# A change to a kernel

A Trainium2 kernel in raw Bass. Each change is traced through the code before it is run; then its result is given, and at the end why.

## The inputs

From the reference program:

~~~python
D_MODEL = 1024
BATCH = 1
SEQ = 256
DEPTH = 2
DEC_BATCH = 8
DEC_SEQ = 16
PAST_LEN = 128
CHUNK = 64
Q_BLOCK = 128
EPS = 1e-6
N_MOD = 6
POOL_GROUPS = 4
POOL_GDIM = 64
POOL_WIDTH = POOL_GROUPS * POOL_GDIM
POOL_WINDOWS = (2, 4, 8, 16)
POOL_HIST = max(POOL_WINDOWS) - 1
GMLP_GROUPS = 4
GMLP_GDIM = 64
GMLP_WIDTH = GMLP_GROUPS * GMLP_GDIM
GMLP_CHUNK = 128
ATT_HEADS = 4
ATT_QK_DIM = 64
ATT_V_DIM = 128
ATT_QK_WIDTH = ATT_HEADS * 2 * ATT_QK_DIM
ATT_WIDTH = ATT_HEADS * ATT_V_DIM
MIX_WIDTH = POOL_WIDTH + GMLP_WIDTH + ATT_WIDTH
IN_WIDTH = POOL_WIDTH + 2 * GMLP_WIDTH + 2 * ATT_QK_WIDTH + ATT_WIDTH
SPLIT_POINTS = (POOL_WIDTH, POOL_WIDTH + GMLP_WIDTH, POOL_WIDTH + 2 * GMLP_WIDTH,
                POOL_WIDTH + 2 * GMLP_WIDTH + ATT_QK_WIDTH,
                POOL_WIDTH + 2 * GMLP_WIDTH + 2 * ATT_QK_WIDTH)
REL_BUCKETS = 32
REL_MAX_DIST = 128
PEER_HEADS = 8
PEER_NKEYS = 128
PEER_EXPERTS = PEER_NKEYS * PEER_NKEYS
PEER_HALF = 128
PEER_TOPK = 16
def setup_inputs(seed: int = 0) -> dict:
    key = jax.random.key(seed)
    ks = jax.random.split(key, 32)
    f32 = jnp.float32
    D = D_MODEL
    def nrm(k, shape, s):
        return jax.random.normal(k, shape, f32) * s
    return {
        'x_prompt': nrm(ks[0], (BATCH, SEQ, D), 1.0),
        'x_sample': nrm(ks[1], (DEC_BATCH, DEC_SEQ, D), 1.0),
        'c_prompt': nrm(ks[2], (BATCH, D), 1.0),
        'c_sample': nrm(ks[3], (DEC_BATCH, D), 1.0),
        'cache_k': nrm(ks[4], (DEPTH, DEC_BATCH, PAST_LEN, ATT_HEADS, 2 * ATT_QK_DIM), 1.0),
        'cache_v': nrm(ks[5], (DEPTH, DEC_BATCH, PAST_LEN, ATT_HEADS, ATT_V_DIM), 1.0),
        'state_pool': nrm(ks[6], (DEPTH, DEC_BATCH, POOL_HIST, POOL_WIDTH), 1.0),
        'rel_bias': nrm(ks[7], (REL_BUCKETS, ATT_HEADS), 0.2),
        'w_ada': nrm(ks[8], (DEPTH, D, N_MOD * D), 0.5 * D ** -0.5),
        'b_ada': nrm(ks[9], (DEPTH, N_MOD * D), 0.02),
        'g_norm': 1.0 + nrm(ks[10], (DEPTH, 2, D), 0.05),
        'w_in': nrm(ks[11], (DEPTH, D, IN_WIDTH), D ** -0.5),
        'w_out': nrm(ks[12], (DEPTH, MIX_WIDTH, D), MIX_WIDTH ** -0.5),
        'w_pool': nrm(ks[13], (DEPTH, POOL_GROUPS, POOL_GDIM, POOL_GDIM), POOL_GDIM ** -0.5),
        's_pool': 1.0 + nrm(ks[14], (DEPTH, POOL_WIDTH), 0.1),
        'g_gv': 1.0 + nrm(ks[15], (DEPTH, GMLP_WIDTH), 0.05),
        'w_s': nrm(ks[16], (DEPTH, GMLP_GROUPS, GMLP_CHUNK, GMLP_CHUNK), GMLP_CHUNK ** -0.5),
        'b_s': 1.0 + nrm(ks[17], (DEPTH, GMLP_GROUPS, GMLP_CHUNK), 0.1),
        'g_qk': 1.0 + nrm(ks[18], (DEPTH, 2, ATT_QK_DIM), 0.05),
        'lam_vecs': nrm(ks[19], (DEPTH, 4, ATT_QK_DIM), 0.1),
        'g_sub': 1.0 + nrm(ks[20], (DEPTH, ATT_WIDTH), 0.05),
        'w_pq': nrm(ks[21], (DEPTH, D, PEER_HEADS * PEER_QDIM), D ** -0.5),
        'sub_keys': nrm(ks[22], (DEPTH, PEER_HEADS, 2, PEER_NKEYS, PEER_HALF), PEER_HALF ** -0.5),
        'u_tab': nrm(ks[23], (DEPTH, PEER_EXPERTS, D), D ** -0.5),
        'v_tab': nrm(ks[24], (DEPTH, PEER_EXPERTS, D), PEER_HEADS ** -0.5),
    }
def setup_inputs(seed=0):
    import zlib
    import numpy as np
    out = dict(_drawn_inputs(seed))
    spreads = {}
    factors = {'s_pool': 2.756, 'lam_vecs': 5.106, 'g_sub': 4.292, 'b_s': 3.014}
    for name, (base, spread) in spreads.items():
        noise = np.random.default_rng([zlib.crc32(name.encode()), seed]).standard_normal(out[name].shape)
        drawn = base * np.exp(spread * noise) if base else spread * noise
        out[name] = __import__('jax').numpy.asarray(drawn.astype(out[name].dtype))
    for name, factor in factors.items():
        out[name] = (out[name] * factor).astype(out[name].dtype)
    return out
~~~

## The kernel

This version passes the check below. Parts that the changes do not touch are left out, as marked.

~~~python
import math
from contextlib import ExitStack
import numpy as np
import concourse.bass as bass
from concourse import mybir
F32 = mybir.dt.float32
BF16 = mybir.dt.bfloat16
U32 = mybir.dt.uint32
ALU = mybir.AluOpType
ACT = mybir.ActivationFunctionType
AX = mybir.AxisListType
DEPTH, D, P = 2, 1024, 128
SEQ, NB, NS, PAST = 256, 8, 16, 128
T = SEQ + NB * NS
KD = D // P
EPS = 1e-6
HIST = 15
SEG = HIST + NS
NMOD = 6
C9 = 1 + NB
H = 4
CHUNK = 64
PH, TOPK, NKEY = 8, 16, 128
NEG = -1e30
BUCKETS = 32
DIST = 512
UNITS = 2 * DEPTH
WIDE = (P, SEQ)
NT = tuple(WIDE[n % 2] // P for n in range(UNITS))
T0 = tuple(sum(NT[:n]) for n in range(UNITS + 1))
TILES = T0[UNITS]
PARTS_OF = (2,) + (1,) * (TILES - 1)
EP0 = tuple(sum(PARTS_OF[:t]) for t in range(TILES + 1))
LINE = (NB * SEG, HIST + SEQ)
C_ID, C_ONE, C_BLK, C_MP, C_MS, C_IOTA, C_SEL, C_CNT = 0, 128, 256, 384, 512, 640, 768, 804
C_EPS = C_CNT + 2 * SEQ + 2
C_N = C_EPS + 1
Q_BADA, Q_GN, Q_SP, Q_GQK, Q_GSUB, Q_BS, Q_GGV, Q_LAM = 0, 48, 64, 66, 68, 72, 328, 584
Q_N = Q_LAM + 256
ZN = 18
Z_ZA, Z_GV, Z_U, Z_V = 8, 10, 12, 14
ZG = [768 + P * n for n in range(8)] + [0, P, 512, 640, 256, 384] + [1792 + P * n for n in range(4)]
PARTS = (("z", ZN), ("maps", 1), ("ck", H), ("cv", H), ("out", KD), ("pq", 2 * PH))
def unit_chunks(n):
    return [(kind, i) for kind, count in PARTS if n % 2 == 0 or kind not in ("ck", "cv") for i in range(count)]
W_AT = {}
for _n in range(UNITS):
    for _kind, _i in unit_chunks(_n):
        W_AT[_n, _kind, _i] = len(W_AT)
WSLOT = KD * P + NKEY
NWR = 6
MAPS = H * P + 2 * 64
ROUNDS = (((0, 4, 3, 5), (4, 8, 7, 9)), ((0, 2, 1, 3), (2, 4, 3, 5), (4, 6, 5, 7), (6, 8, 7, 9)))
R0 = tuple(sum(len(ROUNDS[m % 2]) for m in range(n)) for n in range(UNITS + 1))
TURNS = (2, 1, 2)
TR0 = tuple(sum(TURNS[m % 3] for m in range(t)) for t in range(TILES + 1))
LBANK = (5, 6, 4)
TBANK = ((4, 6), (4,), (6, 4))
PVBANK = (5, 5, 6)
OUTS = tuple(sum((5, 4)[m % 2] for m in range(n)) for n in range(UNITS + 1))
NR = 15
QUAD = 32
NFULL = 4 * 16
NCAND = NFULL + 12 * 4
PAIRS = P // 2
LAG = 16
HEAD = 104
def rows(kind, t, a, b):
    return [(kind, t * P + i) for i in range(a, b)]
def mixed(x, y):
    return [e for pair in zip(x, y) for e in pair]
ORDER = []
for _l in range(DEPTH):
    _t = 3 * _l
    ORDER += rows("u", _t, (P - HEAD) * _l, P) + rows("v", _t, 0, HEAD) + mixed(rows("v", _t, HEAD, P), rows("u", _t + 1, 0, P - HEAD))
    ORDER += rows("u", _t + 1, P - HEAD, P) + rows("u", _t + 2, 0, LAG) + mixed(rows("u", _t + 2, LAG, P), rows("v", _t + 1, 0, P - LAG))
    ORDER += rows("v", _t + 1, P - LAG, P)
    if _l + 1 < DEPTH:
        ORDER += rows("v", _t + 2, 0, HEAD) + mixed(rows("v", _t + 2, HEAD, P), rows("u", _t + 3, 0, P - HEAD))
    else:
        ORDER += rows("v", _t + 2, 0, P)
END = len(ORDER)
AT = {e: p for p, e in enumerate(ORDER)}
TOK_AT = {AT["u", t * P]: t for t in range(TILES)}
GELU_AT = {AT["u", t * P + P - 1] + 1: t for t in range(TILES)}
WT_AT = {AT["v", t * P]: t for t in range(TILES)}
OUT_AT = {AT["v", t * P + P - 1] + 1: t for t in range(TILES)}
RES_AT = {p + (3 if t < TILES - 1 else 0): t for p, t in OUT_AT.items()}
RES_OF = {t: p for p, t in RES_AT.items()}
T_NORM, T_Z, T_MAPS, T_LG, T_TURN, T_ONORM, T_OUT, T_NORM2, T_PQ, T_EXP = 0, 1, 19, 20, 22, 24, 26, 34, 35, 51
COST = [8] + [4] * ZN + [5] + [8, 8, 10, 10, 6, 6] + [4] * KD + [8] + [5] * (2 * PH) + [6] * 16
FIRST = [0] + [7] * ZN + [6] + [9, 9, 12, 12, 8, 8] + [8] * KD + [20] + [11] * (2 * PH) + [6] * 8
LEAD = 24
SPAN = ((0, 0), (0, AT["u", T0[1] * P] - LEAD), (AT["u", 2 * P] + 1, AT["v", 2 * P] + HEAD - 16), (RES_OF[2] + 1, AT["u", T0[3] * P] - LEAD))
def tick_at(n, k):
    a, b = SPAN[n]
    last = T_EXP + 8
    if k >= last:
        t = T0[n] + 1
        return b + LEAD + (AT["u", t * P] - LEAD - b - LEAD) * (k + 1 - last) // 8
    cost = FIRST if n == 1 else COST[:last]
    return a + (b - a) * sum(cost[:k + 1]) // sum(cost)
ADA_G = DEPTH * NMOD // 2
ADA_N = ADA_G * KD
ADA_W = 4 * 512
ADA_SP = 6
ADA_BUF = 7
ADA_LATE = (45, 46, 47)
ADA_LG = (22, 23, 24, 25)
ADA_AT = {3 + 2 * i: (8 + i,) for i in range(7)}
ADA_AT |= {16: (15,), 19: range(16, 20), 20: (20, 21), 22: range(26, 33), 24: range(33, 37)}
ADA_AT |= {26 + i: (37 + i,) for i in range(8)}
SPREAD_AT = {17: 1, 22: 2, 24: 3, 30: 4}
ADA_TURN = [x // ADA_BUF - (x % ADA_BUF < ADA_SP) + 1 for x in range(ADA_N)]
FLIP_AT = {11 + f: (f,) for f in range(6)}
def build(nc, a, o):
    ctx = ExitStack()
    with ctx:
        here = [(nc.sbuf_base + 63) // 64 * 64]
        def at(name, shape, off, dt=F32):
            return nc.alloc_sbuf_tensor_at(name, [P] + shape, dt, offset=off)
        def room(size):
            here[0] += (size + 31) // 32 * 32
            return here[0] - (size + 31) // 32 * 32
        def own(name, shape, dt=F32):
            return at(name, shape, room(int(np.prod(shape)) * (2 if dt == BF16 else 4)), dt)
        cst = own("cst", [C_N])
        par = [own(f"par{l}", [Q_N]) for l in range(DEPTH)]
        xg = [own(f"x{g}", [KD, WIDE[g]]) for g in range(2)]
        hg = [own(f"h{g}", [KD, WIDE[g]]) for g in range(2)]
        mods = [own(f"mods{l}", [NMOD * KD, C9]) for l in range(DEPTH)]
        keys = (2 * P, P, 2 * P)
        bias = [own(f"bias{k}", [H, keys[k]]) for k in range(3)]
        zaE = [own(f"zaE{g}", [2, LINE[g]]) for g in range(2)]
        lam = own("lam", [4 + 128])
        st = own("st", [160])
        resid = own("resid", [P])
        iob = own("iob", [TOPK], BF16)
        eU = [own(f"eU{s}", [P], U32) for s in range(3)]
        eV = [own(f"eV{s}", [P], U32) for s in range(3)]
        adot = [own(f"adot{s}", [P]) for s in range(3)]
        gate = [own(f"gate{s}", [P]) for s in range(3)]
        eF = own("eF", [P])
        cT = own("cT", [KD, 32])
        YS = room(D * 4)
        ysb = at("ysb", [D], YS)
        wring = [own(f"wring{s}", [WSLOT]) for s in range(NWR)]
        G0 = room(NR * D * 4)
        ring = [at(f"ring{s}", [D], G0 + s * D * 4) for s in range(NR)]
        WD = room(P * QUAD * 4)
        Wd = at("Wd", [P, QUAD], WD)
        W = room(38912)
        X1, X2 = W + 16384, W + 24576
        qkT = [at(f"qkT{g}", [2 * H, WIDE[g]], W) for g in range(2)]
        vtok = [at(f"vtok{g}", [g + 1, 512], W + 8192) for g in range(2)]
        zv = [at(f"zv{g}", [g + 1, 256], W + (10240, 12288)[g]) for g in range(2)]
        zuT = [at(f"zuT{g}", [2, WIDE[g]], W + (11264, 14336)[g]) for g in range(2)]
        qpad = at("qpad", [H, NB, 2 * NS], W + 4096)
# ... lines 159 to 178 left out
        def picking(n):
            if n == 0:
                return [sc0], [cand0], [sv0], [si0]
            return sc, cand, sv, si
        def scratch(name, shape, later, first, dt=F32):
            return at(name, shape, later, dt), at(name + "_first", shape, first, dt)
# ... lines 185 to 187 left out
        tvs = scratch("tv", [PH, TOPK], X2 + 7680, WD + 15872)
        half = [PH // 2, TOPK]
        tas = at("ta", [PH, TOPK], X2 + 6656, U32), at("ta_first", half, WD + 10240, U32)
        tbs = at("tb", [PH, TOPK], X2 + 7168, U32), at("tb_first", half, WD + 10496, U32)
        tafs = at("taf", [PH, TOPK], W + 32768, BF16), at("taf_first", half, WD + 10752, BF16)
        tbfs = at("tbf", [PH, TOPK], W + 33024, BF16), at("tbf_first", half, WD + 10880, BF16)
        tifs = at("tif", [PH, TOPK], W + 34816, BF16), at("tif_first", half, WD + 11008, BF16)
        belows = at("below", [PH, TOPK], W + 35072, BF16), at("below_first", half, WD + 11136, BF16)
        picks = [(at(f"pick{j}", [P], W + 33792 + 512 * j), at(f"pick_first{j}", [P // 2], WD + 11264 + 256 * j)) for j in range(2)]
        sifs = scratch("sif", [2 * PH, TOPK], W + 33280, WD + 11776, BF16)
        wada = [at(f"wada{s}", [ADA_W], (WD, WD + 8192, G0 + 28672, G0 + 36864, G0 + 45056, G0 + 53248, G0 + 10240)[s]) for s in range(ADA_BUF)]
        brev = [at(f"brev{k}", [H, keys[k]], G0 + (0, 4096, 6144)[k]) for k in range(3)]
        flip = at("flip", [2, P], G0 + 18432)
        oneh = at("oneh", [DIST], G0 + 19456)
        line = at("line", [DIST], G0 + 21504)
        relb = at("relb", [H], G0 + 23552)
        mpart = [at(f"mpart{s}", [512], YS + s * 2048) for s in range(2)]
        assert here[0] <= nc.sbuf_usable_end, (here[0], nc.sbuf_usable_end)
        ps = ctx.enter_context(nc.psum_tensor("ps", [P, 8, 512], F32))
        line_d = nc.dram_tensor("bias_line", (H, DIST), F32, kind="Internal").ap()
        def sem(name):
            return ctx.enter_context(nc.semaphore(name))
        def sems(name, n):
            return [sem(f"{name}{s}") for s in range(n)]
        ld_first, ld_const, ld_x, ld_hist, ld_bias, st_line, st_out = (sem(n) for n in ("ld_first", "ld_const", "ld_x", "ld_hist", "ld_bias", "st_line", "st_out"))
        ld_ada, ld_adp, ld_w, ld_r = sems("ld_ada", ADA_SP), sems("ld_adp", ADA_BUF), sems("ld_w", NWR), sems("ld_r", NR)
        silu_done, adm_pe, adm_ev, ada_tr, mods_done = (sem(n) for n in ("silu_done", "adm_pe", "adm_ev", "ada_tr", "mods_done"))
        flip_pe, flip_ev, line_pe, line_ev, bias_init, bias_done = (
            sem(n) for n in ("flip_pe", "flip_ev", "line_pe", "line_ev", "bias_init", "bias_done"))
        dve_chain = sem("dve_chain")
        sq_done, ss_pe, ms_done, rt_done, h_done, x_done = (
# ... lines 219 to 231 left out
        tvs_done, texp_done, eu_done, ef_pe, ev_done, sel_done = (
            sem(n) for n in ("tvs_done", "texp_done", "eu_done", "ef_pe", "ev_done", "sel_done"))
        htok_pe, u_dot, gelu_done, w_done, w_pe, wd_zero, wd_done = (
            sem(n) for n in ("htok_pe", "u_dot", "gelu_done", "w_done", "w_pe", "wd_zero", "wd_done"))
        v_pe, y_ev, y_pe, y_add = sem("v_pe"), sem("y_ev"), sem("y_pe"), sem("y_add")
        block = ctx.enter_context(nc.Block())
        def counted(eng):
            count = {}
            def step(ins, s):
                ins.then_inc(s, 1)
                count[s.name] = count.get(s.name, 0) + 1
                eng.wait_ge(s, count[s.name])
            return step
        hist_s = [zaE[0][:, c, :].rearrange("p (b s) -> p b s", b=NB) for c in range(2)]
        def streams(x):
            return x.rearrange("p (b s) -> p b s", b=NB)
        def chunk(n, kind, i):
            return wring[W_AT[n, kind, i] % NWR]
        def loaded(eng, n, kind, i):
            w = W_AT[n, kind, i]
            eng.wait_ge(ld_w[w % NWR], 16 * (w // NWR + 1))
        def used(eng, n, kind, i):
            if kind == "z":
                eng.wait_ge(z_pe, ZN * n + i + 1)
            elif kind == "maps":
                eng.wait_ge(gm_pe, n + 1)
# ... lines 258 to 266 left out
        def _(sp):
# ... lines 268 to 271 left out
            def load_ada(x):
                sp.dma_start(wada[x % ADA_BUF][:], a["wada"][x // KD, x % KD]).then_inc(ld_ada[x], 16)
# ... lines 274 to 286 left out
            def load_w(n, kind, i):
                w = W_AT[n, kind, i]
                if w >= NWR:
                    used(sp, *every[w - NWR])
                dst = chunk(n, kind, i)
                src = {"z": "win", "maps": "maps", "ck": "ckT", "cv": "cv", "out": "wout", "pq": "wpq"}[kind]
                src = a[src][n // 2, n % 2] if kind == "maps" else a[src][n // 2, i]
                sp.dma_start(dst[:, 0:src.shape[-1]], src).then_inc(ld_w[w % NWR], 16)
            def outputs(n):
                g, l = n % 2, n // 2
                sp.wait_ge(qk_done, R0[n + 1])
                sp.dma_start(o[f"k{g}"][l], qkT[g][:, H:2 * H, :]).then_inc(st_out, 16)
                sp.wait_ge(z_ev, ZN * (n + 1))
                sp.dma_start(o[f"v{g}"][l], vtok[g][:]).then_inc(st_out, 16)
                if g == 0:
                    sp.wait_ge(vn_done, n + 1)
                    sp.dma_start(o["gv"][l], zv[0][:, 0, :]).then_inc(st_out, 16)
                for c in range(2):
                    src = hist_s[c][:, :, NS:SEG] if g == 0 else zaE[1][:, c, SEQ:SEQ + HIST]
                    sp.dma_start(o[f"pool{g}"][l, c], src).then_inc(st_out, 16)
            for n in range(UNITS):
                for kind, i in unit_chunks(n):
                    load_w(n, kind, i)
                    if kind == "out" and i == KD - 1:
                        outputs(n)
                        if n == 0:
# ... lines 313 to 317 left out
            for g in range(2):
                sp.wait_ge(y_add, T0[UNITS - 1 + g])
                sp.dma_start(o[f"y{g}"], xg[g][:]).then_inc(st_out, 16)
            sp.wait_ge(st_out, 16 * (OUTS[UNITS] + 2))
        @block.gpsimd
        def _(g):
            g.memset(brev[0][:, :, P:2 * P], NEG).then_inc(bias_init, 1)
            def toeplitz(k, q0, nq, k0, nk, first):
                src = bass.AP(line_d.tensor, DIST // 2 + first - (nq - 1), [[1, nq], [DIST, H], [1, nk]])
                g.dma_start(brev[k][q0:q0 + nq, :, k0:k0 + nk], src).then_inc(ld_bias, 16)
            def bias_windows():
                g.wait_ge(st_line, 16)
                g.wait_ge(bias_init, 1)
                toeplitz(1, 0, P, 0, P, 0)
                toeplitz(2, 0, P, 0, 2 * P, -P)
                for b in range(NB):
                    toeplitz(0, NS * b, NS, 0, PAST, -PAST)
                    toeplitz(0, NS * b, NS, PAST + NS * b, NS, 0)
# ... lines 336 to 338 left out
                if x >= ADA_BUF:
                    g.wait_ge(adm_pe, x - ADA_BUF + 1)
                g.dma_start(wada[x % ADA_BUF][:], a["wada"][x // KD, x % KD]).then_inc(ld_adp[x % ADA_BUF], 16)
            g.wait_ge(flip_pe, 6)
            g.wait_ge(adm_pe, ADA_N)
            for p, (kind, n) in enumerate(ORDER):
                t, i = n // P, n % P
                if p >= NR:
                    before, m = ORDER[p - NR]
                    if before == "u":
                        g.wait_ge(u_dot, m + 1)
                    else:
                        g.wait_ge(v_pe, m // 2 + 1)
                if kind == "u":
                    if i * PARTS_OF[t] % P == 0:
                        g.wait_ge(eu_done, EP0[t] + i * PARTS_OF[t] // P + 1)
                    g.indirect_dma_start(ring[p % NR][:], None, a["u"], bass.IndirectOffsetOnAxis(ap=eU[t % 3][:, i:i + 1], axis=0)).then_inc(ld_r[p % NR], 16)
                else:
                    if i == 0:
                        g.wait_ge(ev_done, t + 1)
                    tok = QUAD * (i % 4) + i // 4
                    g.indirect_dma_start(ring[p % NR][:], None, a["v"], bass.IndirectOffsetOnAxis(ap=eV[t % 3][:, tok:tok + 1], axis=0)).then_inc(ld_r[p % NR], 16)
        @block.scalar
        def _(act):
            step = counted(act)
            def copy(dst, src, **k):
                return act.activation(dst, src, ACT.Copy, **k)
            def rsqrt(dst, src, size, taken):
                step(act.activation(dst, src, ACT.Ln, bias=cst[:, C_EPS:C_EPS + 1], scale=1.0 / size), taken)
                return act.activation(dst, dst, ACT.Exp, scale=-0.5)
            act.wait_ge(ld_first, 16 * 4)
            act.activation(cT[:], cT[:], ACT.Silu).then_inc(silu_done, 1)
            act.wait_ge(line_pe, 1)
            step(copy(line[0:H, :], ps[0:H, 7, :]), line_ev)
            act.dma_start(line_d, line[0:H, :]).then_inc(st_line, 16)
            def ada_copy(x):
                if x % KD < KD - 1:
                    return
                m = x // KD
                act.wait_ge(adm_pe, x + 1)
                if m >= 2:
                    act.wait_ge(ada_tr, m - 1)
                copy(mpart[m % 2][:], ps[:, 2 + m % 2, :]).then_inc(adm_ev, 1)
            ada_copy(KD - 1)
            at_ = [0]
            def gathers(to):
                for p in range(at_[0], to):
                    if p in OUT_AT:
                        outputs(OUT_AT[p])
                    if p in GELU_AT:
                        gelu(GELU_AT[p])
                    if p in WT_AT:
                        diagonals(WT_AT[p])
                at_[0] = max(at_[0], to)
            def tick(n, k):
                gathers(tick_at(n, k))
                if n == 0:
                    for x in ADA_AT.get(k, ()):
                        ada_copy(x)
                    if k == T_LG:
                        for x in ADA_LG:
                            ada_copy(x)
            def clear():
                act.wait_ge(hist_zero, 1)
                act.wait_ge(sel_done, 1)
                copy(Wd[:].rearrange("p q m -> p (q m)"), zaE[1][:, 0, 0:1].broadcast_to([P, P * QUAD])).then_inc(wd_zero, 1)
            def gelu(t):
                act.wait_ge(u_dot, (t + 1) * P)
                act.activation(adot[t % 3][:], adot[t % 3][:], ACT.Gelu).then_inc(gelu_done, 1)
            def diagonals(t):
                act.wait_ge(w_pe, t + 1)
                act.wait_ge(wd_zero, 1)
                if t:
                    act.wait_ge(v_pe, PAIRS * t)
                dst = Wd[:].rearrange("p (q c) m -> p q (c m)", q=4)[:, :, 0:QUAD * QUAD:QUAD + 1]
                copy(dst, ps[:, 7, 0:P].rearrange("p (q c) -> p q c", q=4)).then_inc(wd_done, 1)
            def outputs(t):
                act.wait_ge(v_pe, PAIRS * (t + 1))
                if t:
                    act.wait_ge(y_add, t)
                copy(ysb[:], ps[:, 2:4, :].rearrange("p b d -> p (b d)")).then_inc(y_ev, 1)
            def root(n, w):
                act.wait_ge(ss_pe, 2 * n + w + 1)
                g, l = n % 2, n // 2
                if n and w == 0:
                    act.wait_ge(h_done, 4 * n)
                rsqrt(rs[:, 0:WIDE[g]], ps[:, 6, 0:WIDE[g]], D, ms_done).then_inc(rt_done, 1)
                if g:
                    m = mods[l]
                    for k in range(KD):
                        act.wait_ge(xn_done, 4 * l + 2 * w + k // 4 + 1)
                        ins = act.activation(hg[1][:, k, :], hg[1][:, k, :], ACT.Identity, bias=m[:, 3 * w * KD + k, 0:1], scale=m[:, (3 * w + 1) * KD + k, 0:1])
                        if k % 4 == 3:
                            ins.then_inc(h_done, 1)
            def front(n):
                g, l = n % 2, n // 2
                N, x, h = WIDE[g], xg[g], hg[g]
                tiles = range(T0[n], T0[n + 1])
                if n != 1:
# ... lines 438 to 440 left out
                if l:
                    act.wait_ge(y_add, T0[n - 1])
                else:
                    act.wait_ge(ld_x, 16 * (g + 1))
                for k in range(0, KD, 4):
                    act.activation(sq[g][:, k:k + 4, :], x[:, k:k + 4, :], ACT.Square).then_inc(sq_done, 1)
                root(n, 0)
                for u in range(ZN):
                    tick(n, T_Z + u)
                    if n == 1 and u == 3:
                        softmax(0, 0, 1)
                    if n == 1 and u == 6:
                        indices(0)
                    if n == 1 and u == 8:
                        clear()
                    act.wait_ge(z_pe, ZN * n + u + 1)
                    bank = ps[:, 4 + u % 2, 0:N]
                    if u < Z_ZA:
                        ins = copy(qkT[g][:, u, :], bank)
                    elif u < Z_GV:
                        if g == 0:
                            ins = copy(hist_s[u - Z_ZA][:, :, HIST:SEG], streams(bank))
                        else:
                            ins = copy(zaE[1][:, u - Z_ZA, HIST:HIST + SEQ], bank)
# ... lines 465 to 470 left out
                    for r, (c0, c1, u_sq, u_pe) in enumerate(ROUNDS[g]):
                        if u == u_sq:
                            act.wait_ge(z_ev, ZN * n + u + 1)
                            act.activation(sq[g][:, c0:c1, :], qkT[g][:, c0:c1, :], ACT.Square).then_inc(qksq, 1)
                        if u == u_pe + 1:
# ... lines 476 to 507 left out
                for i, t in enumerate(tiles):
                    tick(n, T_TURN + i)
                    k = t % 3
                    if k == 0:
                        act.wait_ge(apad_zero, l + 1)
                        for b in range(2):
# ... lines 514 to 516 left out
                            for odd in range(2):
                                dst = apad[:, hs].rearrange("p h (c o) q -> p h c o q", o=2)[:, :, :, odd, NS * odd:NS * odd + NS]
                                copy(dst, src[:, :, 0, :].rearrange("p h (c o s) -> p h c o s", o=2, s=NS)[:, :, :, odd, :])
                            copy(aT[:, hs, 1, :], src[:, :, 1, :]).then_inc(tr_ev, 1)
                        act.wait_ge(past_pe, l + 1)
                        copy(o_past[:], ps[:, 4, :]).then_inc(past_ev, 1)
                    elif k == 1:
                        act.wait_ge(tr_pe, TR0[t] + 1)
                        copy(aT[:, :, 0, :], ps[:, 4, :].rearrange("p (h q) -> p h q", h=H)).then_inc(tr_ev, 1)
                    else:
                        for b in range(2):
                            act.wait_ge(tr_pe, TR0[t] + b + 1)
                            if b == 0:
                                act.wait_ge(pv_pe, t)
                            copy(aT[:, 2 * b:2 * b + 2].rearrange("p h k q -> p (h k q)"), ps[:, TBANK[2][b], :]).then_inc(tr_ev, 1)
                    act.wait_ge(pv_pe, t + 1)
                    act.activation(o_sq[k][:], ps[:, PVBANK[k], :], ACT.Square).then_inc(osq, 1)
# ... lines 534 to 548 left out
                def scores_out(u):
                    act.wait_ge(sc_pe, 2 * PH * n + u + 1)
                    for i in range(NT[n]):
                        ins = copy(picking(n)[0][i][:, u, :], ps[:, 6, i * P:(i + 1) * P])
                    ins.then_inc(sc_ev, 1)
                for u in range(2 * PH):
                    tick(n, T_PQ + u)
                    act.wait_ge(q2_pe, 2 * PH * n + u + 1)
                    if u >= 2:
                        act.wait_ge(sc_pe, 2 * PH * n + u - 1)
                    copy(q2[u % 2][n == 0][:, 0:N], ps[:, 4 + u % 2, 0:N]).then_inc(q2_ev, 1)
                    if u == 1:
                        act.wait_ge(st_out, 16 * OUTS[n + 1])
# ... lines 562 to 572 left out
            def softmax(n, t, part):
                act.wait_ge(tvs_done, EP0[t] + part + 1)
                v = tvs[n == 0][:, part * PH // PARTS_OF[t]:(part + 1) * PH // PARTS_OF[t], :]
                act.activation(v, v, ACT.Exp).then_inc(texp_done, 1)
            def indices(t):
                act.wait_ge(ef_pe, t + 1)
                copy(eV[t % 3][:], ps[:, 7, 0:P]).then_inc(ev_done, 1)
            front(0)
            front(1)
# ... lines 582 to 587 left out
        def _(dve):
# ... lines 589 to 612 left out
            def bias_part(f):
                k, half = f // 2, f % 2
                dve.wait_ge(flip_pe, f + 1)
                step(nc.vector.tensor_copy(bias[k][:, 2 * half:2 * half + 2, :].rearrange("p h k -> p (h k)"), ps[:, 7, 0:2 * keys[k]]), flip_ev)
                if f == 5:
                    nc.vector.memset(bias[1][0:CHUNK, :, CHUNK:P], NEG)
                    step(nc.vector.memset(bias[2][0:CHUNK, :, P + CHUNK:2 * P], NEG), bias_done)
            at_ = [0]
            def gathers(to):
                for p in range(at_[0], to):
                    if p in WT_AT:
                        weights(WT_AT[p])
                    if p in RES_AT:
                        y_residual(RES_AT[p])
                    if p < END and ORDER[p][0] == "u":
                        dot(p)
                at_[0] = max(at_[0], to)
            def tick(n, k):
                gathers(tick_at(n, k))
                if n == 0:
                    if k in SPREAD_AT:
                        modulation(SPREAD_AT[k])
                    for f in FLIP_AT.get(k, ()):
                        bias_part(f)
            def dot(p):
                n = ORDER[p][1]
                t, k = n // P, n % P
                if k == 0:
                    dve.wait_ge(htok_pe, t + 1)
                dve.wait_ge(ld_r[p % NR], 16 * (p // NR + 1))
                nc.vector.tensor_tensor_reduce(ring[p % NR][:], ring[p % NR][:], ps[:, 0:2, :].rearrange("p b d -> p (b d)"), 1.0, 0.0,
                                               ALU.mult, ALU.add, adot[t % 3][:, k:k + 1]).then_inc(u_dot, 1)
            def weights(t):
                dve.wait_ge(gelu_done, t + 1)
                tt(adot[t % 3][:], adot[t % 3][:], gate[t % 3][:], ALU.mult).then_inc(w_done, 1)
            def y_residual(t):
                dve.wait_ge(y_pe, t + 1)
                m = mods[t // 3]
                row = 5 * KD
                x = xg[int(t % 3 > 0)]
                if t % 3:
                    cols = slice((t % 3 - 1) * P, (t % 3) * P)
                    for k in range(KD):
                        src = ps[:, 2 + k // 4, k % 4 * P:(k % 4 + 1) * P]
                        ins = stt(x[:, k, cols], src, m[:, row + k, 0:1], x[:, k, cols], ALU.mult, ALU.add)
                    step(ins, y_add)
                    return
                y = ysb[:].rearrange("p (k b s) -> p k b s", k=KD, b=NB)
                src = ps[:, 2:4, :].rearrange("p v (k b s) -> p (v k) b s", k=4, b=NB)
                step(tt(y, src, m[:, row:row + KD, 1:C9].unsqueeze(3).broadcast_to([P, KD, NB, NS]), ALU.mult), chain)
                step(tt(x[:].rearrange("p k n -> p (k n)"), x[:].rearrange("p k n -> p (k n)"), ysb[:], ALU.add), y_add)
            def spread(m, g, row, k0, k1):
                if g:
                    return m[:, row + k0:row + k1, 0:1].broadcast_to([P, k1 - k0, SEQ])
                return m[:, row + k0:row + k1, 1:C9].unsqueeze(3).broadcast_to([P, k1 - k0, NB, NS])
            def prompt_norm(n, w):
                if n == 1 and w == 0:
                    dve.wait_ge(ld_x, 16 * 2)
                dve.wait_ge(rt_done, 2 * n + w + 1)
                r = rs[:, 0:SEQ]
                for k in (0, 4):
                    tt(hg[1][:, k:k + 4, :], xg[1][:, k:k + 4, :], r.unsqueeze(1).broadcast_to([P, 4, SEQ]), ALU.mult).then_inc(xn_done, 1)
            def front(n):
                g, l = n % 2, n // 2
                N, x, h = WIDE[g], xg[g], hg[g]
                tiles = range(T0[n], T0[n + 1])
                pl = par[l]
                lam_init = 0.8 - 0.6 * math.exp(-0.3 * l)
                count = LINE[g]
                def part(v, k0, k1):
                    return v[:, k0:k1, :] if g else v[:, k0:k1, :].rearrange("p k (b s) -> p k b s", b=NB)
                def norm(w):
# ... lines 685 to 693 left out
                    for k in (0, 4):
                        step(tt(h[:, k:k + 4, :], h[:, k:k + 4, :], r.unsqueeze(1).broadcast_to([P, 4, N]), ALU.mult), chain)
                        step(tt(part(h, k, k + 4), part(h, k, k + 4), spread(m, g, 3 * w * KD, k, k + 4), ALU.add), h_done)
                if n != 1:
                    tick(n, T_NORM)
# ... lines 699 to 715 left out
                for u in range(ZN):
# ... lines 717 to 727 left out
                    if u == 12:
                        dve.wait_ge(z_ev, ZN * n + Z_GV)
                        if g == 0:
                            dve.wait_ge(ld_hist, 32 * (l + 1))
# ... lines 732 to 750 left out
                    if u == 14:
                        dve.wait_ge(z_ev, ZN * n + Z_U)
                        sg = vsq[g][:].rearrange("p t (g c) -> p (t g) c", g=4)
                        step(tt(sg, zg, zg, ALU.mult), chain)
# ... lines 755 to 770 left out
                def gmlp():
                    dve.wait_ge(gm_pe, n + 1)
                    reps, wide = ((NB, NS), (2, P))[g]
                    for c in range(2):
                        bs = pl[:, Q_BS + c * P:Q_BS + c * P + wide].unsqueeze(1).broadcast_to([P, reps, wide])
                        src = ps[:, 4, c * N:(c + 1) * N].rearrange("p (n i) -> p n i", n=reps)
                        ins = tt(yv[g][:, c, :].rearrange("p (n i) -> p n i", n=reps), src, bs, ALU.add)
                    step(ins, chain)
                    step(tt(h[:, 2:4, :], yv[g][:], zuT[g][:], ALU.mult), gm_done)
# ... lines 780 to 853 left out
            def differences(l, t):
                lg = lgs[t % 3]
                dve.wait_ge(exp_done, t + 1)
                step(recip(st[:, 16:24], st[:, 16:24]), chain)
                second = st[:, 16 + H:16 + 2 * H]
                step(ts(second, second, lam[:, 3:4], None, ALU.mult), chain)
                for h in range(H):
                    ins = ts(lg[:, h, :], lg[:, h, :], st[:, 16 + h:17 + h], None, ALU.mult)
                step(ins, chain)
                for h in range(H):
                    ins = stt(lg[:, h, :], lg[:, H + h, :], st[:, 16 + H + h:17 + H + h], lg[:, h, :], ALU.mult, ALU.add)
                step(ins, a_done)
# ... lines 866 to 875 left out
                def between(k):
                    if n:
                        tick(n, T_EXP + 8 * i + k)
# ... lines 879 to 947 left out
        def _(pe):
# ... lines 949 to 953 left out
            pe.wait_ge(ld_first, 16 * 4)
            mm(ps[0:H, 7, :], relb[0:BUCKETS, :], oneh[0:BUCKETS, :], start=True, stop=True).then_inc(line_pe, 1)
            pe.wait_ge(silu_done, 1)
            def product(x):
                m, k = x // KD, x % KD
                if x < ADA_SP:
                    pe.wait_ge(ld_ada[x], 16)
                else:
                    pe.wait_ge(ld_adp[x % ADA_BUF], 16 * ADA_TURN[x])
                if k == 0 and m >= 2:
                    pe.wait_ge(adm_ev, m - 1)
                for q in range(4):
                    ins = mm(ps[32 * q:32 * q + 32, 2 + m % 2, :], cT[:, k, :], wada[x % ADA_BUF][:, q * 512:(q + 1) * 512],
                             start=(k == 0), stop=(k == KD - 1), tile_position=(0, 32 * q))
                ins.then_inc(adm_pe, 1)
            def spread(m):
                pe.wait_ge(adm_ev, m + 1)
                pe.wait_ge(line_ev, 1)
                if m:
                    pe.wait_ge(mods_done, 2 * m)
                if m:
                    pe.wait_ge(flip_ev, 6)
                for c in range(4):
                    ins = mm(ps[:, 7, c * 4 * C9:(c + 1) * 4 * C9], mpart[m % 2][:, c * P:(c + 1) * P], sel, start=True, stop=True)
                ins.then_inc(ada_tr, 1)
            for x in range(KD):
                product(x)
            spread(0)
            def turn_bias(f):
                k, half = f // 2, f % 2
                pe.wait_ge(ld_bias, 16 * (2 + 2 * NB))
                pe.wait_ge(ld_const, 16 * 3)
                pe.wait_ge(mods_done, 2)
                if f:
                    pe.wait_ge(flip_ev, f)
                src = brev[k][:, 2 * half:2 * half + 2, :].rearrange("p h k -> p (h k)")
                mm(ps[:, 7, 0:2 * keys[k]], flip[:, int(k == 0), :], src, start=True, stop=True).then_inc(flip_pe, 1)
            at_ = [0]
            turned = [0, 0]
            def gathers(to):
                for p in range(at_[0], to):
                    if p in OUT_AT:
                        turn_outputs(OUT_AT[p])
                    if p in WT_AT:
                        turn_weights(WT_AT[p])
                    if TOK_AT.get(p, 0):
                        tokens(TOK_AT[p])
                    if p < END and ORDER[p][0] == "v" and ORDER[p][1] % 2 == 1:
                        batch(ORDER[p][1] // 2)
                at_[0] = max(at_[0], to)
            def tick(n, k):
                gathers(tick_at(n, k))
                if n == 0:
                    if k in SPREAD_AT:
                        spread(SPREAD_AT[k])
                    for x in ADA_AT.get(k, ()):
                        product(x)
                    for f in FLIP_AT.get(k, ()):
                        turn_bias(f)
            def tokens(t):
                if t:
                    pe.wait_ge(u_dot, t * P)
                g = int(t % 3 > 0)
                cols = slice((t % 3 - 1) * P * g, (t % 3 - 1) * P * g + P)
                for k in range(KD):
                    ins = nc.tensor.transpose(ps[:, k // 4, k % 4 * P:(k % 4 + 1) * P], hg[g][:, k, cols], idn)
                ins.then_inc(htok_pe, 1)
            def turn_indices(t):
                pe.wait_ge(eu_done, EP0[t + 1])
                if t == 0:
                    pe.wait_ge(mods_done, DEPTH * NMOD)
                if turned[0]:
                    pe.wait_ge(ev_done, turned[0])
                if turned[1]:
                    pe.wait_ge(wd_done, turned[1])
                nc.tensor.transpose(ps[:, 7, 0:P], eF[:], idn).then_inc(ef_pe, 1)
                turned[0] += 1
            def turn_weights(t):
                pe.wait_ge(w_done, t + 1)
                pe.wait_ge(ev_done, turned[0])
                if turned[1]:
                    pe.wait_ge(wd_done, turned[1])
                nc.tensor.transpose(ps[:, 7, 0:P], adot[t % 3][:], idn).then_inc(w_pe, 1)
                turned[1] += 1
            def batch(b):
                t, c, q0 = b // PAIRS, b % PAIRS // 2, b % 2 * 2
                if b % PAIRS == 0:
                    pe.wait_ge(wd_done, t + 1)
                    if t:
                        pe.wait_ge(y_add, t)
                at2 = [AT["v", 2 * b + i] for i in range(2)]
                for p in at2:
                    pe.wait_ge(ld_r[p % NR], 16 * (p // NR + 1))
                for half in range(2):
                    for i in range(2):
                        q = q0 + i
                        ins = mm(ps[QUAD * q:QUAD * q + QUAD, 2 + half, :], Wd[:, QUAD * q + c, :], ring[at2[i] % NR][:, half * 512:(half + 1) * 512],
                                 start=(c == 0), stop=(c == P // 4 - 1), tile_position=(0, QUAD * q))
                ins.then_inc(v_pe, 1)
            def turn_outputs(t):
                pe.wait_ge(y_ev, t + 1)
                for k in range(KD):
                    ins = nc.tensor.transpose(ps[:, 2 + k // 4, k % 4 * P:(k % 4 + 1) * P], ysb[:, k * P:(k + 1) * P], idn)
                ins.then_inc(y_pe, 1)
            def front(n):
                g, l = n % 2, n // 2
                N, h = WIDE[g], hg[g]
                tiles = range(T0[n], T0[n + 1])
                def square_sum(k):
                    ins = mm(ps[:, 6, 0:N], ones, sq[g][:, k, :], start=(k == 0), stop=(k == KD - 1))
                    if k == KD - 1:
                        ins.then_inc(ss_pe, 1)
                def weight(kind, i, k):
                    return chunk(n, kind, i)[:, k * P:(k + 1) * P]
                if n != 1:
# ... lines 1069 to 1071 left out
                for k in range(KD):
                    pe.wait_ge(sq_done, 10 * n + k // 4 + 1)
                    square_sum(k)
                for u in range(ZN):
                    tick(n, T_Z + u)
                    if n == 1 and u == 5:
                        turn_indices(0)
                    if u >= 2:
                        pe.wait_ge(z_ev, ZN * n + u - 1)
                    loaded(pe, n, "z", u)
                    if u < Z_GV or Z_U <= u < Z_V:
                        for k in range(KD):
                            if u == 0:
                                pe.wait_ge(h_done, 4 * n + k // 4 + 1)
                            ins = mm(ps[:, 4 + u % 2, 0:N], weight("z", u, k), h[:, k, :], start=(k == 0), stop=(k == KD - 1))
                    else:
                        for i in range(NT[n]):
                            for k in range(KD):
                                ins = mm(ps[:, 4 + u % 2, i * P:(i + 1) * P], h[:, k, i * P:(i + 1) * P], weight("z", u, k), start=(k == 0), stop=(k == KD - 1))
                    ins.then_inc(z_pe, 1)
                    for r, (c0, c1, u_sq, u_pe) in enumerate(ROUNDS[g]):
                        if u == u_pe:
# ... lines 1094 to 1098 left out
                            for c in range(c0, c1):
                                ins = mm(ps[:, 6, (c - c0) * N:(c - c0 + 1) * N], blk, sq[g][:, c, :], start=True, stop=True)
                            ins.then_inc(qkss, 1)
                tick(n, T_MAPS)
# ... lines 1103 to 1111 left out
                ins.then_inc(pool_pe, 1)
                pe.wait_ge(z_ev, ZN * n + ZN - 1)
                pe.wait_ge(vn_done, n + 1)
                pe.wait_ge(ws_done, n + 1)
# ... lines 1116 to 1121 left out
                def logits(i, t):
                    k = t % 3
                    for e in range(4):
                        f = 4 * i + e
                        if f == 0:
                            pe.wait_ge(z_ev, ZN * n + ZN)
                            pe.wait_ge(qk_done, R0[n + 1])
                        elif f == 1:
# ... lines 1130 to 1158 left out
                def turn(i, t):
                    k = t % 3
                    pe.wait_ge(a_done, t + 1)
                    pe.wait_ge(mk_done, 4 * T0[n + 1])
                    for b in range(TURNS[k]):
                        for c in range(4):
                            hd, kb = (c, 0) if k == 1 else (2 * b + c // 2, c % 2)
                            ins = nc.tensor.transpose(ps[:, TBANK[k][b], c * P:(c + 1) * P], lgs[k][:, hd, kb * P:(kb + 1) * P], idn)
                        ins.then_inc(tr_pe, 1)
# ... lines 1168 to 1198 left out
                for i, t in enumerate(tiles):
                    tick(n, T_ONORM + i)
                    pe.wait_ge(osq, t + 1)
                    if i:
                        pe.wait_ge(oms, t)
                    mm(ps[:, 4, :], ones, o_sq[t % 3][:], start=True, stop=True).then_inc(oss, 1)
                for c in range(KD):
                    tick(n, T_OUT + c)
# ... lines 1207 to 1223 left out
                def scores(u):
                    pe.wait_ge(q2_ev, 2 * PH * n + u + 1)
                    if u:
                        pe.wait_ge(sc_ev, 2 * PH * n + u)
                    keys_ = chunk(n, "pq", u)[:, KD * P:WSLOT]
                    for i in range(NT[n]):
                        ins = mm(ps[:, 6, i * P:(i + 1) * P], q2[u % 2][n == 0][:, i * P:(i + 1) * P], keys_, start=True, stop=True)
                    ins.then_inc(sc_pe, 1)
# ... lines 1232 to 1260 left out
def buckets():
    r = np.arange(-DIST // 2, DIST // 2)
    n = np.abs(r)
    large = np.minimum(15, 8 + np.floor(2 * np.log2(np.maximum(n, 8) / 8) + 1e-9).astype(int))
    bucket = np.where(r > 0, 16, 0) + np.where(n < 8, n, large)
    return (bucket[None, :] == np.arange(BUCKETS)[:, None]).astype(np.float32)
# ... lines 1267 to 1283 left out
def flips():
    i = np.arange(P)
    f128 = i[:, None] + i[None, :] == P - 1
    f16 = (i[:, None] // NS == i[None, :] // NS) & (i[:, None] % NS + i[None, :] % NS == NS - 1)
    return np.stack([f128, f16], axis=1).astype(np.float32)
def kernel(x_prompt, x_sample, c_prompt, c_sample, cache_k, cache_v, state_pool, rel_bias, w_ada, b_ada,
# ... lines 1290 to 1293 left out
    A = np.asarray
    con = np.ascontiguousarray
    def columns(w, at):
        w = A(w).reshape(DEPTH, KD, P, -1)
        return np.stack([w[..., c:c + P] for c in at], axis=1).transpose(0, 1, 3, 2, 4).reshape(DEPTH, len(at), P, KD * P)
    c = np.concatenate([A(c_prompt), A(c_sample)])
    small = [
# ... lines 1301 to 1303 left out
        np.tile(A(g_qk).transpose(0, 2, 1), (1, 2, 1)),
        A(g_sub).reshape(DEPTH, H, P).transpose(0, 2, 1),
        np.repeat(A(b_s).reshape(DEPTH, 2, 2, P), 64, axis=2).transpose(0, 2, 1, 3).reshape(DEPTH, P, 2 * P),
# ... lines 1307 to 1310 left out
    wss = np.tile(A(w_s)[:, :, :NS, :NS].transpose(0, 3, 1, 2), (1, NB, 1, NB))
# ... lines 1312 to 1338 left out
    ins = {n: nc.dram_tensor(f"in_{n}", v.shape, F32, kind="ExternalInput").ap() for n, v in given.items()}
    outs = {n: nc.dram_tensor(f"out_{n}", s, F32, kind="ExternalOutput").ap() for n, s in wanted.items()}
# ... lines 1341 to 1354 left out
~~~

## The check

Each version is built for the chip and then run in the instruction-level simulator with its race detector on. The run must end, and the outputs must be finite and agree with the reference within bounds. A version can fail by a data race, a semaphore race, a deadlock, NaN or inf, wrong values, a read of memory that it has not written, or a refusal by the build. The simulator fills memory that was never written with NaN and refuses most reads of bytes that still belong to an earlier tile.

## Change 1, to the kernel above

~~~diff
--- before.py
+++ after.py
@@ -48,7 +48,7 @@
     for _kind, _i in unit_chunks(_n):
         W_AT[_n, _kind, _i] = len(W_AT)
 WSLOT = KD * P + NKEY
-NWR = 6
+NWR = 4
 MAPS = H * P + 2 * 64
 ROUNDS = (((0, 4, 3, 5), (4, 8, 7, 9)), ((0, 2, 1, 3), (2, 4, 3, 5), (4, 6, 5, 7), (6, 8, 7, 9)))
 R0 = tuple(sum(len(ROUNDS[m % 2]) for m in range(n)) for n in range(UNITS + 1))
@@ -58,7 +58,7 @@
 TBANK = ((4, 6), (4,), (6, 4))
 PVBANK = (5, 5, 6)
 OUTS = tuple(sum((5, 4)[m % 2] for m in range(n)) for n in range(UNITS + 1))
-NR = 15
+NR = 18
 QUAD = 32
 NFULL = 4 * 16
 NCAND = NFULL + 12 * 4
@@ -72,8 +72,9 @@
 ORDER = []
 for _l in range(DEPTH):
     _t = 3 * _l
-    ORDER += rows("u", _t, (P - HEAD) * _l, P) + rows("v", _t, 0, HEAD) + mixed(rows("v", _t, HEAD, P), rows("u", _t + 1, 0, P - HEAD))
-    ORDER += rows("u", _t + 1, P - HEAD, P) + rows("u", _t + 2, 0, LAG) + mixed(rows("u", _t + 2, LAG, P), rows("v", _t + 1, 0, P - LAG))
+    _h = (HEAD, P)[_l]
+    ORDER += rows("u", _t, (P - HEAD) * _l, P) + rows("v", _t, 0, _h) + mixed(rows("v", _t, _h, P), rows("u", _t + 1, 0, P - _h))
+    ORDER += rows("u", _t + 1, P - _h, P) + rows("u", _t + 2, 0, LAG) + mixed(rows("u", _t + 2, LAG, P), rows("v", _t + 1, 0, P - LAG))
     ORDER += rows("v", _t + 1, P - LAG, P)
     if _l + 1 < DEPTH:
         ORDER += rows("v", _t + 2, 0, HEAD) + mixed(rows("v", _t + 2, HEAD, P), rows("u", _t + 3, 0, P - HEAD))
@@ -88,8 +89,8 @@
 RES_AT = {p + (3 if t < TILES - 1 else 0): t for p, t in OUT_AT.items()}
 RES_OF = {t: p for p, t in RES_AT.items()}
 T_NORM, T_Z, T_MAPS, T_LG, T_TURN, T_ONORM, T_OUT, T_NORM2, T_PQ, T_EXP = 0, 1, 19, 20, 22, 24, 26, 34, 35, 51
-COST = [8] + [4] * ZN + [5] + [8, 8, 10, 10, 6, 6] + [4] * KD + [8] + [5] * (2 * PH) + [6] * 16
-FIRST = [0] + [7] * ZN + [6] + [9, 9, 12, 12, 8, 8] + [8] * KD + [20] + [11] * (2 * PH) + [6] * 8
+COST = [8] + [4] * ZN + [5] + [8, 8, 10, 10, 20, 6] + [4] * KD + [8] + [5] * (2 * PH) + [6] * 16
+FIRST = [0] + [7] * ZN + [6] + [9, 9, 12, 12, 24, 8] + [8] * KD + [20] + [11] * (2 * PH) + [6] * 8
 LEAD = 24
 SPAN = ((0, 0), (0, AT["u", T0[1] * P] - LEAD), (AT["u", 2 * P] + 1, AT["v", 2 * P] + HEAD - 16), (RES_OF[2] + 1, AT["u", T0[3] * P] - LEAD))
 def tick_at(n, k):
@@ -142,8 +143,6 @@
         gate = [own(f"gate{s}", [P]) for s in range(3)]
         eF = own("eF", [P])
         cT = own("cT", [KD, 32])
-        YS = room(D * 4)
-        ysb = at("ysb", [D], YS)
         wring = [own(f"wring{s}", [WSLOT]) for s in range(NWR)]
         G0 = room(NR * D * 4)
         ring = [at(f"ring{s}", [D], G0 + s * D * 4) for s in range(NR)]
@@ -201,8 +200,9 @@
         oneh = at("oneh", [DIST], G0 + 19456)
         line = at("line", [DIST], G0 + 21504)
         relb = at("relb", [H], G0 + 23552)
-        mpart = [at(f"mpart{s}", [512], YS + s * 2048) for s in range(2)]
+        mpart = [at(f"mpart{s}", [512], G0 + 6 * 4096 + s * 2048) for s in range(2)]
         assert here[0] <= nc.sbuf_usable_end, (here[0], nc.sbuf_usable_end)
+        ysb = [hg[int(t in (1, 2))][:].rearrange("p k n -> p (k n)")[:, 0:D] for t in range(TILES)]
         ps = ctx.enter_context(nc.psum_tensor("ps", [P, 8, 512], F32))
         line_d = nc.dram_tensor("bias_line", (H, DIST), F32, kind="Internal").ap()
         def sem(name):
@@ -416,7 +416,8 @@
                 act.wait_ge(v_pe, PAIRS * (t + 1))
                 if t:
                     act.wait_ge(y_add, t)
-                copy(ysb[:], ps[:, 2:4, :].rearrange("p b d -> p (b d)")).then_inc(y_ev, 1)
+                act.wait_ge(htok_pe, (1, 3, 3, 4, 4, 4)[t])
+                copy(ysb[t], ps[:, 2:4, :].rearrange("p b d -> p (b d)")).then_inc(y_ev, 1)
             def root(n, w):
                 act.wait_ge(ss_pe, 2 * n + w + 1)
                 g, l = n % 2, n // 2
@@ -657,10 +658,10 @@
                         ins = stt(x[:, k, cols], src, m[:, row + k, 0:1], x[:, k, cols], ALU.mult, ALU.add)
                     step(ins, y_add)
                     return
-                y = ysb[:].rearrange("p (k b s) -> p k b s", k=KD, b=NB)
+                y = ysb[t].rearrange("p (k b s) -> p k b s", k=KD, b=NB)
                 src = ps[:, 2:4, :].rearrange("p v (k b s) -> p (v k) b s", k=4, b=NB)
                 step(tt(y, src, m[:, row:row + KD, 1:C9].unsqueeze(3).broadcast_to([P, KD, NB, NS]), ALU.mult), chain)
-                step(tt(x[:].rearrange("p k n -> p (k n)"), x[:].rearrange("p k n -> p (k n)"), ysb[:], ALU.add), y_add)
+                step(tt(x[:].rearrange("p k n -> p (k n)"), x[:].rearrange("p k n -> p (k n)"), ysb[t], ALU.add), y_add)
             def spread(m, g, row, k0, k1):
                 if g:
                     return m[:, row + k0:row + k1, 0:1].broadcast_to([P, k1 - k0, SEQ])
@@ -1053,7 +1054,7 @@
             def turn_outputs(t):
                 pe.wait_ge(y_ev, t + 1)
                 for k in range(KD):
-                    ins = nc.tensor.transpose(ps[:, 2 + k // 4, k % 4 * P:(k % 4 + 1) * P], ysb[:, k * P:(k + 1) * P], idn)
+                    ins = nc.tensor.transpose(ps[:, 2 + k // 4, k % 4 * P:(k % 4 + 1) * P], ysb[t][:, k * P:(k + 1) * P], idn)
                 ins.then_inc(y_pe, 1)
             def front(n):
                 g, l = n % 2, n // 2
~~~

### Trace

1. Hunks in order.
- `NWR` 6 to 4: slots of `wring` and `ld_w`, index `w % NWR`.
- `NR` 15 to 18: slots of `ring` and `ld_r`; `G0` room grows to 73728 B.
- `ORDER`: layer 1 runs all v rows of tile 3 before any u row of tile 4; layer 0 is unchanged.
- `COST`, `FIRST`: weight of tick 24; shifts `tick_at`.
- `YS` and the old `ysb` are removed.
- `mpart` moves to `G0 + 24576 + s * 2048`, inside `ring[6]`.
- `ysb[t]` aliases `hg[1]` for t = 1, 2 and `hg[0]` for t = 0, 3, 4, 5.
- ACT `outputs`: new wait on `htok_pe`, writes `ysb[t]`.
- DVE `y_residual`: writes and reads `ysb[t]` for t = 0, 3.
- PE `turn_outputs`: reads `ysb[t]`.

2. Space. Change: −2 × 4608 (`WSLOT` = 1152 floats) + 3 × 4096 − 4096 = −1024 B. The total shrinks, so the assert holds.

3. `mpart` placement. `relb` ends at 23568 and `wada[2]` starts at 28672, so 24576..28672 overlaps no other start-up tensor. Is the first gather into `ring[6]` (p = 6, row u 6) ordered after the last `mpart` access? Writers: `ada_copy`; readers: PE `spread(m)`. The gather with i = 0 waits on `g.wait_ge(eu_done, EP0[0] + 1)`. ADA_G = 6, so m = 0..5; `spread(0)` runs at start and `SPREAD_AT` covers 1..4 at ticks 17, 22, 24, 30 of unit 0. The call `spread(5)`, which reads `mpart[1]` after `ADA_LATE`, is in lines left out.

4. Placing `spread(5)` from printed lines. `turn_indices(0)` in unit 1 waits `mods_done >= DEPTH * NMOD` = 12, so it is issued before that. Unit 0 is layer 0, which needs m = 0..2 only, so its own path does not force `spread(5)` early. The Pool queue waits `adm_pe >= 48`, which orders the products but not the ACT copy or `spread(5)`. The other guard is `eu_done >= 1`, raised by DVE in `experts` of unit 0; `modulation(5)` on DVE waits for the spread. Whether `modulation(5)` precedes the first `eu_done` increment in DVE order is left out. `ADA_AT` ends at tick 33 with x = 44, and DVE's `SPREAD_AT` ends at tick 30, well before `T_EXP` = 51. This remains an open risk with no fault shown on printed lines.

5. `NWR` = 4. `load_w` waits `used(sp, *every[w - NWR])` and `loaded` waits `16 * (w // NWR + 1)`; both follow `NWR`. Does any stage hold more than 4 chunks? `ck` has H = 4 chunks and `cv` 4. Unit 0: z w = 0..17, maps 18, ck 19..22, cv 23..26, out 27..34. ck 3 (w = 22) needs maps released (`gm_pe`), which precedes `logits`. cv 0 needs ck 0 released, cv 3 needs ck 3; four of each fit at once. `scores(u)` holds pq chunk u while u+1 is multiplied, at most 2 live. SP `outputs(n)` follows out chunk 7, which waits for out chunk 3, and ACT waits `st_out` only at pq u = 1. The release rules for ck, cv, out and pq are left out; the printed part closes no cycle.

6. `NR` = 18. Slot reuse waits on `ORDER[p - NR]`: `u_dot >= m + 1` or `v_pe >= m // 2 + 1`. A v pair must be live together. In mixed runs the pair lies 2 positions apart, far below 18. At the joins the first part ends on an odd row (103, 111, 127), so no pair is split.

7. `ORDER` for l = 1, `_h` = 128: u(3, 24..127), v(3, 0..127), empty mix, u(4, 0..127), u(5, 0..15), mix, v(4, 112..127), v(5). Every row appears once. With A = `AT["u", 512]`, `OUT_AT` of tile 3, `TOK_AT` of tile 4 both fall at A, and `RES_AT` of tile 3 at A + 3. PE at A: `turn_outputs(3)` (needs `y_ev >= 4`), then `tokens(4)` (needs `u_dot >= 512`, met). ACT `outputs(3)` needs `v_pe >= 256`, `y_add >= 3`, `htok_pe >= 4`; `tokens(3)` was issued earlier. DVE: `dot` at A waits `htok_pe >= 5`, then `y_residual(3)` at A + 3. No wait points backwards.

8. Ticks of unit 3. `b` = A − 24; ticks 51..58 end at b. For k ≥ 59, t = 5: from A to `AT["u", 640] − 24` = A + 104, monotone. Formerly A was 24 rows before the end of v(3); it now sits after it; `y_residual(3)` runs inside the picking ticks of tile 5, and touches only `hg[0]`, `xg[0]`, `mods[1]` and banks 2, 3.

9. The `htok_pe` table. t = 0: `hg[0]` is read by `tokens(0)`, count 1. t = 1, 2: `hg[1][:, 0:1024]` flat covers k = 0..3 of both tiles, read by `tokens(1)` and `tokens(2)`, count 3. `TOK_AT` of tile 2 precedes v(1), so PE issues `tokens(2)` before `turn_outputs(1)`; no cycle. t = 3, 4, 5: `hg[0]`, read by `tokens(3)`, count 4; `tokens(4)`, `tokens(5)` read `hg[1]`. The pq matmuls that read h precede the last picking that feeds `eu_done`, the v gathers and `v_pe`, so they are finished. For `hg[1]` at t = 1, the pq matmuls cover both tiles at once.

10. Does `ysb[t]` collide with the next unit's `h`? Tile 0: unit 2 writes `hg[0]` after DVE's own `y_residual(0)`, and `y_add >= 1` follows every read of `ysb[0]`. Tiles 1, 2: `ysb` is `hg[1]` while unit 2 works on `hg[0]`; unit 3 waits `y_add >= T0[2]` = 3 (`T0` = 0, 1, 3, 4, 6), and `prompt_norm` writes `hg[1]` after `rt_done`, downstream of that wait. `y_add` 3 follows `y_pe` 3, the last read of `ysb[2]`. Tile 3 uses `hg[0]` while unit 3 works on `hg[1]`; tiles 4, 5 use `hg[0]`, which no later unit writes.

11. Successive uses of one alias: `outputs(t)` keeps `act.wait_ge(y_add, t)`, which follows `y_pe` of t − 1 and the DVE reads. In `y_residual(0)` the DVE write of `y` follows `y_pe >= 1`, hence the PE reads. The operand is fp32 SBUF, [128, 1024], contiguous in both `hg` shapes; `copy` writes all of it before the first read.

12. `COST`/`FIRST`. All three engines call the same `tick_at`, and the span ends are unchanged; ticks before 24 come earlier, later ones bunch. For unit 1, a = 0, b = 208 − 24 + … = `AT["u", 128]` − 24 = 128 + 104 + 1 − 24 = 209; the FIRST sum is 126 + 6 + 74 + 64 + 20 + 176 + 48 = 514. `WT_AT` of tile 0 is 128. `indices(0)` and `clear()` at ticks 7 and 9 sit at 209 × 63 // 514 = 25 or less, ahead of it. `OUT_AT` of tile 1 moving to another tick of unit 2 writes only `hg[1]` and uses banks 2, 3, which the printed front code leaves alone after start-up.

13. Weighing. No printed line yields a certain fault. The aliasing of `ysb` onto `hg` is closed by `act.wait_ge(htok_pe, (1, 3, 3, 4, 4, 4)[t])` and `act.wait_ge(v_pe, PAIRS * (t + 1))` and, before the next unit's writes, by DVE's own `y_residual(0)` for unit 2 and `act.wait_ge(y_add, T0[n - 1])` for unit 3. The riskiest new access is the gather into `ring[6]` over `mpart`, guarded by `g.wait_ge(eu_done, ...)`, with the position of `spread(5)` unseen; a deadlock from four weight slots is the lesser possibility. The version is expected to pass.

Verdict before the run: it passes the check (chance of passing: 66 in 100).

### Result

The version deadlocked.

~~~text
DeadlockException: Deadlock detected!
simulate(): machine quiescent with 10 timeline(s) still parked — deadlock:
  Core 0: PE waits for DVE, DVE waits for ACT, ACT waits for PE.
  Core 0: PE is stuck at I-14764 (EventSemaphore, just before kernel.py:1051): y_add (Sem219) is 1 and must be >= 2. DVE I-10078 (TensorScalarPtr, kernel.py:658) would add 1, but comes 13 instructions after I-10060, where DVE is stuck; 4 more instructions would add to it.
  Core 0: DVE is stuck at I-10060 (Max, kernel.py:831): sc_ev (Sem202) is 40 and must be >= 41. ACT I-7547 (Activation, kernel.py:365) would add 1, but comes 2 instructions after I-7544, where ACT is stuck; 23 more instructions would add to it.
  Core 0: ACT is stuck at I-7544 (EventSemaphore, just before kernel.py:365): q2_pe (Sem199) is 41 and must be >= 42. PE I-14778 (Matmult, kernel.py:1241) would add 1, but comes 13 instructions after I-14764, where PE is stuck; 22 more instructions would add to it.
  Core 0: PL is stuck at I-3353 (RegisterMove, just before kernel.py:360): v_pe (Sem216) is 128 and must be >= 129. PE I-14768 (Matmult, kernel.py:1051) would add 1, but comes 4 instructions after I-14764, where PE is stuck; 255 more instructions would add 
~~~

## Trying a fix

PE is held in `batch(128)`, the first v pair of tile 2, by `pe.wait_ge(y_add, t)`: 1, needed 2. The missing count is DVE's `y_residual(1)`. In `ORDER`, `AT["v", 256]` = `OUT_AT` of tile 1 = 640, so the batch sits at 641 but `RES_AT` puts the residual at 643. Unit 2's span is 385 to 728. With 20 in `COST` its sum is 315, and tick `T_PQ + 9` ends at 385 + 343 * 237 // 315 = 643, exclusive: PE takes 641, DVE leaves 643 for a later tick. DVE waits for `sc_ev` 41, ACT for `q2_pe` 42, and PE gives that only after this tick. The old sum 301 gave 639 and 644. The residual must be at or before the dependent batch in position; retuning `COST` would leave that to chance. Tile 4 has the same gap (1409, 1411).

~~~diff
--- before.py
+++ after.py
@@ -87,5 +87,5 @@
 WT_AT = {AT["v", t * P]: t for t in range(TILES)}
 OUT_AT = {AT["v", t * P + P - 1] + 1: t for t in range(TILES)}
-RES_AT = {p + (3 if t < TILES - 1 else 0): t for p, t in OUT_AT.items()}
+RES_AT = {p + (1 if t < TILES - 1 else 0): t for p, t in OUT_AT.items()}
 RES_OF = {t: p for p, t in RES_AT.items()}
 T_NORM, T_Z, T_MAPS, T_LG, T_TURN, T_ONORM, T_OUT, T_NORM2, T_PQ, T_EXP = 0, 1, 19, 20, 22, 24, 26, 34, 35, 51
~~~

Residual and batch now share 641, and 1409 for tile 4, so no tick end can part them. DVE runs `weights(2)` at 640 first, so PE gets `w_done` and ACT can write the diagonals. `SPAN[3]` starts at 793 instead of 795, still past the residual of tile 2 at 792. No space or count changes. The main risk is the new layer 1 order: the left-out code of `front(3)` must let ACT reach `outputs(3)` before DVE waits for `tokens(4)`. Chance of passing: 68 in 100.

The patched version passed the check.

The run confirms that the cycle is gone and that no second fault stood behind it, the layer 1 order included, where the forecast guessed at left-out lines; the patched version was not run on a chip. The patch cures the fault. It gives up two positions of slack before DVE waits for `y_pe`, and shifts unit 3's ticks slightly. "Tile 4 has the same gap" holds for positions, but unit 3's `tick_at` values stop at 1128, so no run showed a fault there; that part is a precaution.

## Why change 1 failed

`gathers(to)` runs `range(at_[0], to)`, so a wait at one position and the increment it needs at a later one are cut apart when a tick end falls after the first and at or before the second. The cut deadlocks if the engine that owes the increment must, before its next tick, wait for work that the blocked engine does only later. The kernel before the change had the same gap between `batch` and `RES_AT`; only the cost sum protected it, because its ticks stepped over the gap.

The rule comes from the code and the message. The Trainium skill, "Debugging Trainium Hangs", names unsatisfiable semaphore waits as a cause of hangs, so a chip would be expected to hang too (not run).

The trace in hindsight. Step 12 went wrong: "All three engines call the same `tick_at`, and the span ends are unchanged". It assumed that shared boundaries are safe wherever they fall, computed ticks for unit 1 only, and for unit 2 looked only at memory ("`OUT_AT` of tile 1 moving to another tick"). No step quoted `pe.wait_ge(y_add, t)` in `batch`. Step 7's "No wait points backwards" covered tile 3 only, where `RES_AT` precedes the next v rows by a wide margin.

Comparing `RES_AT` with the trigger `ORDER[p][1] % 2 == 1` gives the forbidden tick ends 642 and 643, and tabulating `tick_at(2, k)` gives 643 at k = 44. The `sc_ev` link is in lines left out, but this window was printed. The patched version closes it by moving `RES_AT`, with the new `COST` kept.

Step 8 is off by one: in the old mix `u` row 0 of tile 4 followed v row 104, leaving 23 rows. Step 12's "the span ends are unchanged" is false for unit 3: `SPAN[3]` ends at `AT["u", T0[3] * P] - LEAD`, which the new `ORDER` moves 23 positions later, so in that unit the ticks before 24 come later, not earlier as step 12 says; this is not part of the reported cycle. Step 13 carried the error of step 12 into the verdict "The version is expected to pass"; neither risk it ranked, `mpart` in `ring[6]` or four weight slots, is in the cycle, and the patched version passed with both left as they were.

To carry over. When a change moves the cost weights that cut a shared position list into ticks, list every wait at position p that is met by another engine's work at a later position, and recompute the tick boundaries of every unit to see whether one lands between the two. Where one does, check whether the other engine can reach its next tick without the blocked one.
